# Respacing of the form-making steps over the first four heads, and of the first channel set's load and addition in form_step

A Trainium2 kernel in Tile, reviewed for correctness before it was run.

## The reference

~~~python
import math
import jax, jax.numpy as jnp
from jax import lax
import numpy as np
D_MODEL = 2048
BATCH = 1
SEQ = 256
DEPTH = 1
N_HEADS = 16
QK_NOPE_DIM = 128
ROPE_DIM = 64
V_HEAD_DIM = 128
Q_LORA_RANK = 512
KV_LORA_RANK = 512
MLA_WIDTH = N_HEADS * V_HEAD_DIM
CONV_WIDTH = D_MODEL
CONV_K = 3
ROPE_THETA = 10000.0
RMS_EPS = 1e-6
BLOCK_Q = 128
IN_SPLIT = [
    Q_LORA_RANK,
    KV_LORA_RANK,
    ROPE_DIM,
    MLA_WIDTH,
    CONV_WIDTH,
    CONV_WIDTH,
    CONV_WIDTH,
    CONV_WIDTH,
    D_MODEL,
    D_MODEL,
]
IN_TOTAL = sum(IN_SPLIT)
kernel_name = "hybrid_mla_shortconv_gated_merge"
def _rmsnorm(x, g):
    xf = x.astype(jnp.float32)
    r = lax.rsqrt(jnp.mean(xf * xf, axis=-1, keepdims=True) + RMS_EPS)
    return (xf * r * g.astype(jnp.float32)).astype(x.dtype)
def _rope_tables(positions):
    inv_freq = ROPE_THETA ** (-jnp.arange(0, ROPE_DIM, 2, dtype=jnp.float32) / ROPE_DIM)
    ang = positions.astype(jnp.float32)[..., None] * inv_freq
    return jnp.cos(ang), jnp.sin(ang)
def _apply_rope(x, cos, sin):
    xf = x.astype(jnp.float32)
    x1, x2 = jnp.split(xf, 2, axis=-1)
    out = jnp.concatenate([x1 * cos - x2 * sin, x1 * sin + x2 * cos], axis=-1)
    return out.astype(x.dtype)
def _causal_mla_attention(q_nope, q_rope, k_nope, k_rope, v):
    b, s, h, _ = q_nope.shape
    nb = s // BLOCK_Q
    scale = 1.0 / math.sqrt(QK_NOPE_DIM + ROPE_DIM)
    qn_blocks = q_nope.reshape(b, nb, BLOCK_Q, h, QK_NOPE_DIM).transpose(1, 0, 2, 3, 4)
    qr_blocks = q_rope.reshape(b, nb, BLOCK_Q, h, ROPE_DIM).transpose(1, 0, 2, 3, 4)
    key_pos = jnp.arange(s, dtype=jnp.int32)
    def one_block(args):
        qn, qr, blk = args
        sc = (jnp.einsum('bqhd,bkhd->bhqk', qn, k_nope)
              + jnp.einsum('bqhr,bkr->bhqk', qr, k_rope)).astype(jnp.float32) * scale
        q_pos = blk * BLOCK_Q + jnp.arange(BLOCK_Q, dtype=jnp.int32)
        mask = key_pos[None, :] <= q_pos[:, None]
        sc = jnp.where(mask[None, None], sc, -jnp.inf)
        p = jax.nn.softmax(sc, axis=-1).astype(v.dtype)
        return jnp.einsum('bhqk,bkhd->bqhd', p, v)
    out = lax.map(one_block, (qn_blocks, qr_blocks, jnp.arange(nb, dtype=jnp.int32)))
    return out.transpose(1, 0, 2, 3, 4).reshape(b, s, h, V_HEAD_DIM)
def setup_inputs(seed: int = 0) -> dict:
    key = jax.random.key(seed)
    ks = jax.random.split(key, 16)
    f32 = jnp.float32
    def w(k, shape, fan_in):
        return jax.random.normal(k, shape, f32) * (fan_in ** -0.5)
    def gain(k, n):
        return 1.0 + 0.02 * jax.random.normal(k, (n,), f32)
    x = jax.random.normal(ks[0], (BATCH, SEQ, D_MODEL), f32)
    start = jax.random.randint(ks[1], (BATCH, 1), 0, 1024, dtype=jnp.int32)
    positions = start + jnp.arange(SEQ, dtype=jnp.int32)[None, :]
    return {
        "x": x,
        "positions": positions,
        "pre_norm_g": gain(ks[2], D_MODEL),
        "w_in": w(ks[3], (D_MODEL, IN_TOTAL), D_MODEL),
        "q_a_norm_g": gain(ks[4], Q_LORA_RANK),
        "w_q_b": w(ks[5], (Q_LORA_RANK, N_HEADS * (QK_NOPE_DIM + ROPE_DIM)), Q_LORA_RANK),
        "kv_a_norm_g": gain(ks[6], KV_LORA_RANK),
        "w_kv_b": w(ks[7], (KV_LORA_RANK, N_HEADS * (QK_NOPE_DIM + V_HEAD_DIM)), KV_LORA_RANK),
        "conv_w": w(ks[8], (CONV_K, CONV_WIDTH), CONV_K),
        "w_o_mla": w(ks[9], (MLA_WIDTH, D_MODEL), MLA_WIDTH),
        "w_o_conv": w(ks[10], (CONV_WIDTH, D_MODEL), CONV_WIDTH),
        "w_out": w(ks[11], (D_MODEL, D_MODEL), D_MODEL),
        "post_norm_g": gain(ks[12], D_MODEL),
    }
def reference(x, positions, pre_norm_g, w_in, q_a_norm_g, w_q_b, kv_a_norm_g, w_kv_b,
              conv_w, w_o_mla, w_o_conv, w_out, post_norm_g):
    b, s, _ = x.shape
    cos, sin = _rope_tables(positions)
    for _layer in range(DEPTH):
        h = _rmsnorm(x, pre_norm_g)
        proj = jnp.einsum('bsd,de->bse', h, w_in)
        cuts = [int(c) for c in np.cumsum(IN_SPLIT)[:-1]]
        (q_a, c_kv, k_rope, z_mla, c_in, b_gate, c_gate, z_conv,
         g_mla, g_conv) = jnp.split(proj, cuts, axis=-1)
        q = jnp.einsum('bsr,re->bse', _rmsnorm(q_a, q_a_norm_g), w_q_b)
        q = q.reshape(b, s, N_HEADS, QK_NOPE_DIM + ROPE_DIM)
        q_nope, q_rope = q[..., :QK_NOPE_DIM], q[..., QK_NOPE_DIM:]
        kv = jnp.einsum('bsr,re->bse', _rmsnorm(c_kv, kv_a_norm_g), w_kv_b)
        kv = kv.reshape(b, s, N_HEADS, QK_NOPE_DIM + V_HEAD_DIM)
        k_nope, v = kv[..., :QK_NOPE_DIM], kv[..., QK_NOPE_DIM:]
        q_rope = _apply_rope(q_rope, cos[:, :, None, :], sin[:, :, None, :])
        k_rope = _apply_rope(k_rope, cos, sin)
        attn = _causal_mla_attention(q_nope, q_rope, k_nope, k_rope, v)
        attn = attn.reshape(b, s, MLA_WIDTH) * jax.nn.silu(z_mla)
        y_mla = jnp.einsum('bse,ed->bsd', attn, w_o_mla)
        u = c_gate * c_in
        u_pad = jnp.pad(u, ((0, 0), (CONV_K - 1, 0), (0, 0)))
        conv = sum(conv_w[k] * u_pad[:, k:k + s] for k in range(CONV_K))
        y_conv = jnp.einsum('bse,ed->bsd', b_gate * conv * jax.nn.silu(z_conv), w_o_conv)
        merged = jax.nn.sigmoid(g_mla) * y_mla + jax.nn.sigmoid(g_conv) * y_conv
        out = jnp.einsum('bsd,de->bse', merged, w_out)
        x = x + _rmsnorm(out, post_norm_g)
    return x
_drawn_inputs = setup_inputs
def setup_inputs(seed=0):
    import zlib
    import numpy as np
    out = dict(_drawn_inputs(seed))
    spreads = {}
    factors = {'q_a_norm_g': 8.0, 'kv_a_norm_g': 8.0, 'post_norm_g': 4.103}
    for name, (base, spread) in spreads.items():
        noise = np.random.default_rng([zlib.crc32(name.encode()), seed]).standard_normal(out[name].shape)
        drawn = base * np.exp(spread * noise) if base else spread * noise
        out[name] = __import__('jax').numpy.asarray(drawn.astype(out[name].dtype))
    for name, factor in factors.items():
        out[name] = (out[name] * factor).astype(out[name].dtype)
    return out
~~~

## The kernel before

This version passed the check below.

Parts that the change does not touch are left out, as marked.

~~~python
import math
from contextlib import ExitStack
import numpy as np
import concourse.bass as bass
import concourse.tile as tile
from concourse import mybir
from concourse._compat import with_exitstack
from concourse.masks import make_causal_mask, make_identity
F32 = mybir.dt.float32
F32R = mybir.dt.float32r
I32 = mybir.dt.int32
AF = mybir.ActivationFunctionType
ALU = mybir.AluOpType
PSUM = bass.MemoryType.PSUM
P = 128
S = 256
NT = S // P
D = 2048
KD = D // P
H = 16
DN = 128
DR = 64
DV = 128
R = 512
KR = R // P
HG = 2
NG = H // HG
HV = 4
NV = H // HV
EPS = 1e-6
SCALE = 1.0 / math.sqrt(DN + DR)
MASKED = -3e38
LOWEST = -3.4e38
UNIT = 2048
LINE = 32
HALF = UNIT // 2
SQ = S // 4
XW = S + R
PV = {}
# ... lines 40 to 46 left out
PV_N = _at
# ... lines 48 to 61 left out
FINE = _parts_exact(9, 7)
COARSE = _parts_exact(16, 3)
_terms = [(2.0**29 * c, 0, c) for c in FINE] + [(2.0**14 * c, 1, c) for c in FINE]
TERMS = [(w, c) for m, w, c in sorted(_terms, reverse=True) if m > 2.0**-29]
@with_exitstack
def tile_layer(ctx: ExitStack, tc: tile.TileContext, xw, w0, xb, x, pos, pvec, post_g, wc, wz, wcv, wkr, wqk, wqr, wv, cwr, wsq, out):
# ... lines 68 to 70 left out
    const = ctx.enter_context(tc.tile_pool(name="const", bufs=1))
    top = ctx.enter_context(tc.tile_pool(name="top", bufs=1, side="right"))
    ssq = top.tile([P, NT, LINE // 2], F32, name="ssq")
    part = top.tile([P, LINE], F32, name="part")[:, :NT]
    row_s = [top.tile([P, LINE], F32, name=f"fss{t}")[:, :1] for t in range(NT)]
    row_r = [top.tile([P, LINE], F32, name=f"frr{t}")[:, :1] for t in range(NT)]
    ident = top.tile([P, P], F32, name="ident")
    top.tile([P, 184 - P], F32, name="top_pad")
    wpool = ctx.enter_context(tc.tile_pool(name="wpool", bufs=1))
    psum = ctx.enter_context(tc.tile_pool(name="psum", bufs=1, space=PSUM))
    dram = ctx.enter_context(tc.tile_pool(name="dram", bufs=1, space=bass.MemoryType.DRAM))
# ... lines 82 to 89 left out
    SETS = (1, 2, 3)
    set_unit, set_at = {}, {}
    SLOTS = (
# ... lines 93 to 103 left out
    for h in range(H):
# ... lines 105 to 108 left out
        head = [(h, i) for i in range(4)]
        if h // HV in SETS and h % HV == 1:
            head[2:2] = made[h]
        else:
            head[3:3] = made[h]
        order += (first if h == 0 else []) + head
    for i, j in order:
        if i == "z":
            u_gate[j // 4][j % 4] = add(wz[j // 4, j % 4])
        elif i in ("a", "r", "v"):
            u_grp[i, j] = add({"a": wqk, "r": wqr, "v": wv}[i][j], R if i == "r" else UNIT)
        elif i // 4 in SETS and i % 4 < 2:
            v = i // 4
            block = {"q": wcv[4 * v], "p": wcv[4 * v + 1]}
# ... lines 123 to 132 left out
    PART = (0, 2, 1, 3)
# ... lines 134 to 153 left out
    def load_raw(i):
# ... lines 155 to 158 left out
        if t is None:
            t = wpool.tile([P, UNIT], F32, name=f"raw{i}", tag="raw", bufs=3)
        if i == 0:
            pieces = [(S, XW, w0), (XW, 2 * XW, xb[0])]
        elif i in (1, 2):
            pieces = [(j * XW, (j + 1) * XW, xb[2 * i - 1 + j]) for j in range(2)]
        elif i in u_first:
            pieces = []
        else:
# ... lines 168 to 178 left out
    def split_unit(i):
# ... lines 180 to 184 left out
        if i == u_kr:
            t = t[:, :w].rearrange("p (k c) -> p k c", k=KD)
            for h in range(2):
                both = wpool.tile([P, HALF], F32R, name=f"whi{i}_{h}", tag="whi", bufs=5)
# ... lines 189 to 194 left out
        if i <= u_qa[-1]:
            hi, lo = (wpool.tile([P, HALF], F32R, name=f"{o}{i}", tag=o, bufs=5) for o in ("whi", "wlo"))
# ... lines 197 to 203 left out
        for h in range(0, w, HALF):
            n = min(HALF, w - h)
            if i == u_out[3, 2]:
                both = spool.tile([P, 2, HALF], F32R, name=f"whl{i}_{h}", tag=LAST[len(last_parts)], bufs=1)
                last_parts.append(both)
                hi, lo = both[:, 0, :], both[:, 1, :]
            else:
                hi = wpool.tile([P, HALF], F32R, name=f"whi{i}_{h}", tag="whi", bufs=5)
                lo = wpool.tile([P, HALF], F32R, name=f"wlo{i}_{h}", tag="wlo", bufs=5)
# ... lines 213 to 236 left out
    def bank(name, tag="mm", bufs=2):
        return psum.tile([P, 512], F32, name=name, tag=tag, bufs=bufs)
# ... lines 239 to 262 left out
    pv = const.tile([P, -(-PV_N // LINE) * LINE + S], F32, name="pv")
# ... lines 264 to 268 left out
    const.tile([P, P], F32, name="place")
    mhalf = const.tile([P, 1], F32, name="mhalf")
    nc.gpsimd.memset(mhalf[:, :], -0.5)
    hpi = const.tile([P, 1], F32, name="hpi")
    nc.gpsimd.memset(hpi[:, :], math.pi / 2)
    warm = const.tile([P, 1], F32, name="warm")
# ... lines 275 to 279 left out
    const.tile([P, LINE - 8 + 112 + P], F32, name="const_pad")
    r_x = const.tile([P, S], F32, name="r_x")
    r_both = const.tile([P, LINE], F32, name="r_both")
# ... lines 283 to 285 left out
    hp = main.enter_context(tc.tile_pool(name="hp", bufs=1, reuse_waits="tile"))
    def both_tile(n, i):
        return hp.tile([P, 4, 2 * S], F32R, name=f"{n}_both{i}", tag=f"both{i}", bufs=1)
# ... lines 289 to 296 left out
    fp = fstack.enter_context(tc.tile_pool(name="fp", bufs=1, side="right"))
    def at_tile(name, v, shape=(P, HALF), dt=F32):
        return fp.tile(list(shape), dt, name=name, tag=f"at{v}", bufs=1)
# ... lines 300 to 302 left out
    cv_f = fp.tile([P, KD // 2, S], F32, name="cv_f")
    def other_half(name, shape, dt):
        return fp.tile(shape, dt, name=name, tag="other", bufs=1)
    x_half = other_half("x_half", [P, UNIT], F32)
    bstack = ctx.enter_context(ExitStack())
    bp = bstack.enter_context(tc.tile_pool(name="bp", bufs=1, side="right"))
    estack = main.enter_context(ExitStack())
    early_pool = estack.enter_context(tc.tile_pool(name="early_pool", bufs=1))
    lstack = ctx.enter_context(ExitStack())
    lp = lstack.enter_context(tc.tile_pool(name="lp", bufs=1, side="right"))
    qa = lp.tile([P, KR, 2 * S], F32R, name="qa")
    ckv = lp.tile([P, KR, 2 * S], F32R, name="ckv")
    cos_t = bp.tile([P, S], F32, name="cos_t")
    sin_t = bp.tile([P, S], F32, name="sin_t")
    kr = bp.tile([P, 2, S], F32R, name="kr")
    mask = bp.tile([P, 3 * P], F32, name="mask")
# ... lines 319 to 324 left out
    room = early_pool.tile([P, 3 * HALF], F32, name="room")
    early[u_qa[3]], early[u_qa[4]] = x_tok[0][:, : 2 * XW], x_half[:, : 2 * XW]
    early[u_qa[5]] = room[:, : 2 * XW]
    def temp(name, shape=(P, S), dt=F32, bufs=2, tag=None):
        tag, n = tag or name.rstrip("0123456789_"), shape[-1]
        if n % LINE == 0:
            return bp.tile(list(shape), dt, name=name, tag=tag, bufs=bufs)
        return bp.tile([P, -(-n // LINE) * LINE], dt, name=name, tag=tag, bufs=bufs)[:, :n]
    def turned(src, via, n, far=None, queue=nc.gpsimd):
# ... lines 334 to 336 left out
        if far is None:
            far = dram.tile([P, P * n], F32, name="far", tag=f"far{n}", bufs=4)[:, :]
# ... lines 339 to 372 left out
    def input_norm():
# ... lines 374 to 381 left out
        far = dram.tile([NT, S // NT], F32, name="far_r")
# ... lines 383 to 466 left out
    def latent_norm(name, pss, then=None):
# ... lines 468 to 476 left out
        far = dram.tile([P, NT * R], F32, name=f"far_{name}")
# ... lines 478 to 545 left out
    def group_a(g, together=False):
# ... lines 547 to 549 left out
        q = narrow([f"qn{g}_{j}" for j in range(HG)], w, 0, qa, ({}, {}) if g else (cv2, cv2))
        in_set = h // 4 in SETS and h % 4 < 2
        kws = (cv2, cv2) if in_set else ({"tag": "y", "bufs": 1}, {"tag": "st", "bufs": 1})
        keys = lambda: narrow([f"kn{g}_{j}" for j in range(HG)], w, HG, ckv, kws)
# ... lines 554 to 608 left out
    def softmax(h, sc, wide_sc, behind):
# ... lines 610 to 627 left out
        def second():
            for t in range(NT):
# ... lines 630 to 633 left out
                )
                if h // HV in SETS and h % HV == 0:
                    tc.keep_in_program_order(now)
            nc.vector.reciprocal(rs[:, :], sm[:, :])
# ... lines 638 to 666 left out
    far_cv, far_m = (
        [dram.tile([P, NT * 512], F32, name=f"far_{n}{g}") for g in range(4)] for n in ("cv", "m")
# ... lines 669 to 695 left out
    def channels(h, i):
        if h // 4 in SETS and h % 4 < 2:
            for what, u in u_head[h][i]:
                set_step(h // 4, what, take(u))
# ... lines 700 to 738 left out
            set_part["3"] = at_tile(f"form3_{at}", at, (P, 4, 2, P), F32R)
        tc.keep_in_program_order(
            nc.sync.dma_start(
                out=form_slot(n).rearrange("p k j c -> p (k j c)").bitcast(F32), in_=far_form[n][:, : 8 * P]
            )
        )
    def split_sum(j, name):
        halves = set_s(j) if name == "V7" else [set_t[:, :HALF], set_t[:, HALF:]]
        parts = []
        for h, half in enumerate(halves):
            hi = wpool.tile([P, HALF], F32R, name=f"chi{j}_{name}_{h}", tag="whi", bufs=5)
            lo = wpool.tile([P, HALF], F32R, name=f"clo{j}_{name}_{h}", tag="wlo", bufs=5)
            split_act(hi[:, :], lo[:, :], half)
            parts.append((hi, lo))
        if name in ("V5", "V6"):
            set_add(set_t, wcv[4 * j + (name == "V6"), 1])
        return parts
    SET_BANK = {"X": ("x", 1), "Y": ("y", 1), "Z": ("cv", 2), "W": ("cv", 2)}
    def set_bank(j, b):
        if (j, b) not in set_ps:
            tag, bufs = SET_BANK[b]
            set_ps[j, b] = bank(f"set{j}_{b}", tag=tag, bufs=bufs)
        return set_ps[j, b]
    def set_product(j, f, b, w):
        first = (j, b) not in set_ps
        ps = set_bank(j, b)
        for k in range(4):
            if f in ("5", "3", "6", "7"):
                a = [form_slot(f)[:, k, i, :] for i in range(2)]
            else:
                i, t = {"11": (0, 0), "12": (1, 0), "22": (1, 1)}[f]
                a = [x_both[:, 4 * i + k, o + t * P : o + (t + 1) * P] for o in (0, S)]
            product(ps[:, :], a, w(k, 512), first and k == 0, k == 3, **({} if first else {"skip_group_check": True}))
    def set_copy(j, name, b, dst):
        set_res[j, name] = dst
        tc.keep_in_program_order(nc.scalar.activation(dst, set_ps[j, b][:, :], AF.Copy))
    def set_join(dst, a, b, op):
        nc.vector.tensor_tensor(dst, a, b, op=op)
    def set_step(j, what, w):
        if what == "Q1":
            set_product(j, "11", "X", w)
            set_copy(j, "a", "X", temp("cg", (P, 512), bufs=1)[:, :])
            set_form("7")
        elif what == "V5":
            set_product(j, "5", "Z", w)
            set_copy(j, "c", "Z", cv_t(j, 1))
        elif what == "V6":
            set_product(j, "6", "X", w)
            set_copy(j, "b", "X", cv_t(j, 0))
        elif what == "V3":
            set_product(j, "3", "Z", w)
        elif what == "V7":
            set_product(j, "7", "X", w)
            c = set_res[j, "c"]
            set_join(c, c, set_ps[j, "X"][:, :], ALU.subtract)
            set_join(c, set_ps[j, "W"][:, :], c, ALU.add)
        elif what == "Q2":
            set_product(j, "12", "Y", w)
        elif what == "V4":
            set_product(j, "22", "X", w)
        elif what[0] == "q":
            pss = [set_bank(j, "Z"), set_bank(j, "W")]
            quarter(pss, w, what[1], (None, 2), (1, 0) if what[1] == 2 else (0, 1), skip_group_check=True)
            if what[1] == 3:
                b = set_res[j, "b"]
                set_join(b, set_ps[j, "Z"][:, :], b, ALU.subtract)
        else:
            quarter([set_ps[j, "Y"], set_ps[j, "X"]], w, what[1], (None, None), skip_group_check=True)
            if what[1] == 3:
                a, b, c = (set_res[j, n] for n in "abc")
                nc.vector.scalar_tensor_tensor(c, set_ps[j, "X"][:, :], r_sq[:, 1:2], c, op0=ALU.mult, op1=ALU.mult)
                set_join(a, set_ps[j, "Y"][:, :], a, ALU.add)
                nc.vector.scalar_tensor_tensor(b, a, r_sq[:, 0:1], b, op0=ALU.mult, op1=ALU.mult)
    def channels_done(j, n):
        for t in range(NT):
            ps, r = cv_ps["now"][t], r_col[:, t : t + 1]
            w, u = cv_w[:, t, :], cv_t(j, t)
            if n == 0:
                nc.scalar.activation(u, ps[:, :], AF.Copy, scale=r)
            elif n == 1:
                nc.vector.scalar_tensor_tensor(u, ps[:, :], r, u, op0=ALU.mult, op1=ALU.mult)
            elif n == 2:
                nc.scalar.activation(w, ps[:, :], AF.Copy, scale=r)
            else:
                g = temp("cg", (P, 512), bufs=1)
                nc.scalar.activation(g[:, :], ps[:, :], AF.Silu, scale=r)
                nc.vector.tensor_tensor(w, w, g[:, :], op=ALU.mult)
    def channels_join(j, t):
        u, w = cv_t(j, t), cv_w[:, t, :]
        nc.vector.tensor_tensor(u, u, w, op=ALU.mult)
        via = temp("cw", (P, 512), bufs=2) if t else temp("mv2", (P, 512), bufs=1, tag="mv2x")
        go, _ = turned(u, via, 4, far_cv[j][:, 512 * t : 512 * (t + 1)])
        go()
        return lambda: None
    def taps(j, ts, tiles=None):
        def bring(dst, src):
            tc.keep_in_program_order(nc.gpsimd.dma_start(out=dst, in_=src))
        def tap(d):
            cw = temp("cw", (P, 512), bufs=2)
            bring(cw[:, :], cwr[2 - d : 3 - d, 512 * j : 512 * (j + 1)].to_broadcast([P, 512]))
            return cw
        def join(dst, a, b, op):
            tc.keep_in_program_order(nc.vector.tensor_tensor(dst, a, b, op=op))
        both = []
        for i, t in enumerate(ts):
            u, parts = cv_t(j, t), []
            for d in (1, 2):
                m = tiles and tiles[i]
                m = m[d - 1] if m else temp(f"mv{d}", (P, 512), bufs=1, tag=f"mv{d}x")
                if t:
                    bring(m[:d, :], cv_slots[P - d :, j % 2, 0, :])
                else:
                    tc.keep_in_program_order(nc.gpsimd.memset(m[:d, :], 0.0))
                bring(m[d:, :], u[: P - d, :])
                parts.append(m[:, :])
            both.append((u, parts))
        cws = [tap(d) for d in (1, 2)]
        yield
        for u, parts in both:
            for a, cw in zip(parts, cws):
                join(a, a, cw[:, :], ALU.mult)
            join(parts[0], parts[0], parts[1], ALU.add)
        cw = tap(0)
        yield
        for u, parts in both:
            join(u, u, cw[:, :], ALU.mult)
            join(u, u, parts[0], ALU.add)
        yield
    cv_w = bp.tile([P, NT, 512], F32, name="cv_w")
    KH = KD // 2
    FORMS = ("11", "5", "6", "7", "22", "3", "12")
    far_form = {n: dram.tile([P, KH * 2 * P], F32, name=f"far_form{n}") for n in FORMS}
    def make_forms():
        kq = 2
        keep = tc.keep_in_program_order
        area = room[:, :HALF].rearrange("p (i k s) -> p i k s", i=2, k=kq)
        sums_2 = [room[:, HALF + i * S : HALF + (i + 1) * S].rearrange("p (k c) -> p k c", k=kq) for i in range(2)]
        size = kq * 2 * P
        n_form = 0
        set_part["3"] = at_tile("form3_first", 3, (P, 4, 2, P), F32R)
        for c in range(KH // kq):
            for i in range(2):
                hi, lo = (
                    x_both.tiles[c // 2 * 2 + i][:, c % 2 * kq : c % 2 * kq + kq, o : o + S].bitcast(F32) for o in (0, S)
                )
                keep(nc.vector.tensor_tensor(area[:, i], hi, lo, op=ALU.add))
            yield
            a11, a21 = area[:, 0, :, :P], area[:, 0, :, P:]
            a12, a22 = area[:, 1, :, :P], area[:, 1, :, P:]
            v, w = (f[:, :, :] for f in sums_2)
            for n, o, a, b, op in (
                ("5", v, a21, a22, ALU.subtract), ("7", w, a11, a21, ALU.subtract),
                ("6", v, v, a11, ALU.subtract), ("3", w, a12, v, ALU.add),
            ):
                keep(nc.vector.tensor_tensor(o, a, b, op=op))
                if n != "7" and c < 4 // kq:
                    f = form_slot(n)[:, kq * c : kq * (c + 1)]
                    hi, lo = f[:, :, 0, :], f[:, :, 1, :]
                    f = f.bitcast(F32)
                else:
                    at = 3 * HALF // 2 + n_form % 3 * size
                    n_form += 1
                    f = room[:, at : at + size].rearrange("p (k j c) -> p k j c", k=kq, j=2)
                    hi, lo = f[:, :, 0, :].bitcast(F32R), f[:, :, 1, :].bitcast(F32R)
                keep(nc.scalar.activation(hi, o, AF.Copy))
                keep(nc.vector.tensor_tensor(lo, o, hi.bitcast(F32), op=ALU.subtract))
                yield
                to = far_form[n][:, c * size : (c + 1) * size].rearrange("p (k j c) -> p k j c", k=kq, j=2)
                keep(nc.scalar.dma_start(out=to, in_=f))
        while True:
            yield
    def copied_form(u, n):
        i, t = {"11": (0, 0), "12": (1, 0), "22": (1, 1)}[n]
        w = 4 * 2 * P
        part = x_both.tiles[2 * u + i][:, :, :].rearrange("p k (j t c) -> p t k j c", j=2, t=NT)[:, t]
        to = far_form[n][:, u * w : (u + 1) * w].rearrange("p (k j c) -> p k j c", k=4, j=2)
        tc.keep_in_program_order(nc.scalar.dma_start(out=to, in_=part.bitcast(F32)))
    form, sums = {}, {}
    def bring_form(n):
        tc.keep_in_program_order(
            nc.sync.dma_start(
                out=form[n][:, :, :, :].rearrange("p k j c -> p (k j c)").bitcast(F32), in_=far_form[n][:, :]
            )
        )
    form_steps = make_forms()
    tap, coming, ps_by_head = None, [], {}
    def arrive():
        coming.pop(0)()
    def score(h, later=False):
        made_here = scores(h)
        def start():
            second = made_here(bool(later))
            def end():
                ps_by_head[h], come = second()
                coming.append(come)
            return end
        def rest():
            start()()
        return start if later == "two" else rest if later else rest()
    def form_step(h, i):
        if h < 3:
            for _ in range((3, 2, 2)[i] if h < 3 else 1):
                next(form_steps)
        j = h // 4 + 1
        if h % 4 == 3 and j in SETS:
            if i == 0:
                set_load(j)
            elif i == 1:
                set_add_t(j)
            else:
                if j > SETS[0]:
                    set_form("5")
                if j == SETS[-1]:
                    set_form("3", 0)
    far_at = {v: dram.tile([P, HALF], F32, name=f"far_at{v}") for v in (0, 1)}
    m_raw = []
    def turned_unit(far, both, first, tag=None, queue=nc.sync):
        box = []
        def load():
            name = f"turned_{both.name}{first}"
            if tag:
                t = spool.tile([P, UNIT], F32, name=name, tag=tag, bufs=1)
            else:
                t = wpool.tile([P, UNIT], F32, name=name, tag="raw", bufs=3)
            for i, f in enumerate(far):
                tc.keep_in_program_order(queue.dma_start(out=t[:, i * 1024 : (i + 1) * 1024], in_=f[:, :]))
            box.append(t)
            if tag:
                m_raw.append(t)
        def split(i):
            def go(keep=False):
                for t in range(NT):
                    o = i * 1024 + t * 512
                    split_turned(box[0][:, o : o + 512], both[first + i], t, keep)
            return go
        return [[load if i == 0 else None, split(i), None, None] for i in range(len(far))]
    def split_turned(src, both, t, keep=False):
        ts, lo = slice(t * P, (t + 1) * P), slice(t * P + S, (t + 1) * P + S)
        split_act(quarters(both[:, :, ts]), quarters(both[:, :, lo]), by_rows(src, 4), keep)
    class Late(list):
        def __init__(self, name, make):
            list.__init__(self, [None] * 4)
            self.name, self.make = name, make
        def __getitem__(self, i):
            if list.__getitem__(self, i) is None:
                self[i] = self.make(i)
            return list.__getitem__(self, i)
    at_b, cv_b = (Late(n, lambda i, n=n: both_tile(n, i)) for n in ("at", "cv"))
    def split_branch(i):
        for t in range(NT):
            split_turned(at_t(i)[:, t, :], at_b[i], t, True)
    def at_home(i):
        at_now[i] = at_tile(f"at_back{i}", i)
        tc.keep_in_program_order(nc.sync.dma_start(out=at_now[i][:, :], in_=far_at[i][:, :]))
    cv_u = [u for a, b in ((0, 2), (2, 4)) for u in turned_unit(far_cv[a:b], cv_b, a)]
    for h in range(H):
        v, at = divmod(h, HV)
        if h == H - 2:
            estack.close()
            lstack.close()
            mstack = ctx.enter_context(ExitStack())
            fleft = main.enter_context(tc.tile_pool(name="fleft", bufs=1, reuse_waits="tile"))
            form["11"] = fleft.tile([P, KH, 2, P], F32R, name="form_11", tag="f11", bufs=1)
            for u in range(2):
                early[u_first[u]] = sums["rt", u] = fleft.tile([P, UNIT], F32, name=f"first_rt{u}", tag=f"rt{u}", bufs=1)
            mvp = mstack.enter_context(tc.tile_pool(name="mvp", bufs=1))
            tap = taps(3, (1, 0), [[mvp.tile([P, 512], F32, name=f"mv_{d}") for d in (1, 2)], None])
            next(tap)
        if at == 0:
            for i in range(4):
                gates(v, i)
                if v == 0 and i == 0:
                    ckv_come()
                elif v == 0 and i == 1:
                    key_rope()
                elif v == 0 and i == 2:
                    latent_split("qa", qa, "q_g")
                elif v and i == 0:
                    arrive()
                elif v and i == 1:
                    pt = turn(ps_by_head.pop(h - 1))
                elif v and i == 2:
                    o = values(h - 1, pt)
                    next(o)
                    finish_all(make("v", v))
                    scored = score(h, later="two")
                    finish_all(o)
                if v == 2 and i:
                    copied_form(1, ("11", "12", "22")[i - 1])
                if v in SETS and i == 0:
                    set_load_s(v)
                if v in SETS and i == 3:
                    set_add_s(v, 0)
            if not v:
                copied_form(0, "11")
                latent_split("ckv", ckv, "kv_g")
            gates_done(v)
            if v:
                scored = scored()
            if v in SETS:
                set_add_s(v, 1)
        if h == 0:
            ahead(u_grp["r", 0])
            for i, n in zip(first, ("12", "22", None)):
                finish_all(make(*i))
                if n:
                    copied_form(0, n)
        if h in (6, 10):
            tc.keep_in_program_order(nc.sync.dma_start(out=far_at[h // 4 - 1][:, :], in_=at_now[h // 4 - 1][:, :]))
        channels(h, 0)
        if h == H - 1:
            at_home(1)
        if at == 2:
            score(h)
        if v and at == 0:
            scored()
            arrive()
        form_step(h, 0)
        if h == H - 1:
            next(tap)
        if h == 0:
            score(h)
        if at in (1, 3) and h < H - 1:
            arrive()
        if at == 0:
            coming.append(gates_turn(v, 0))
        channels(h, 1)
        if at == 0:
            arrive()
            coming.append(gates_turn(v, 1))
        else:
            pt = turn(ps_by_head.pop(h - 1))
        if h == H - 1:
            split_branch(0)
        if h == H - 2:
            score(h + 1)
        if at == 2 or at == 3 and h < H - 1:
            next(tap)
        if at == 2:
            arrive()
        form_step(h, 1)
        steps = [make(*i, *([at == 3] if i[0] == "a" else [])) for i in made[h]]
        made_first = v in SETS and at == 1
        if made_first:
            for g in steps:
                next(g)
        channels(h, 2)
        form_step(h, 2)
        if h == H - 1:
            split_branch(1)
            bring_form("11")
        if at:
            steps.append(values(h - 1, pt))
        for g in steps[len(made[h]) if made_first else 0 :]:
            next(g)
        if not at:
            arrive()
            if v:
                coming.append(channels_join(v - 1, 0))
        ahead_by_one = at in (0, 2) and h < H - 2
        if ahead_by_one:
            rest = score(h + 1, later=True)
        finish_all(*(steps if made_first else steps[::-1]))
        if h == H - 1:
            pt = turn(ps_by_head.pop(h))
        channels(h, 3)
        if h == H - 2:
            at_home(0)
        if ahead_by_one:
            rest()
        if at > 1 and h < H - 2:
            next(tap)
        while len(coming) > ahead_by_one and h < H - 1:
            arrive()
        if h == H - 1:
            load_raw(done["raw"])
            split_unit(done["split"])
            done.update(raw=done["raw"] + 1, split=done["split"] + 1)
            finish_all(values(h, pt))
            split_branch(3)
        if at == 3:
            coming.append(channels_join(v, 1))
        if at in (1, 2) and h < H - 3:
            tap = taps(v, (2 - at,))
            next(tap)
    coming.append(channels_join(3, 0))
    while coming:
        arrive()
    mstack.close()
    bstack.close()
    fstack.close()
    right = ctx.enter_context(ExitStack())
    wides = right.enter_context(tc.tile_pool(name="wides", bufs=1, side="right", reuse_waits="tile"))
    spool = right.enter_context(tc.tile_pool(name="spool", bufs=1, side="right", reuse_waits="tile"))
    LAST = ("f5", "f6")
    last_parts = []
    def form_tile(pool, n):
        return pool.tile([P, KH, 2, P], F32R, name=f"form_{n}", tag=f"f{n}", bufs=1)
    def sum_tile(name, tag, u):
        pool = fleft if tag == "rt" else spool
        return pool.tile([P, UNIT], F32, name=name, tag=f"{tag}{u}", bufs=1)
    def first_sums(tag):
        for u in range(2):
            sums[tag, u] = sum_tile(f"first_{tag}{u}", tag, u)
    form["5"] = form_tile(spool, "5")
    first_sums("rb")
    for n in ("3", "12"):
        form[n] = form_tile(spool, n)
    first_sums("rc")
    for n in ("6", "7", "22"):
        form[n] = form_tile(spool, n)
    def wide(name, tag, bufs=1):
        return wides.tile([P, 512], F32, name=name, tag=tag, bufs=bufs)
    kept = {}
    def keep(key, t):
        kept[key] = dram.tile([P, 512], F32, name="kept_" + "_".join(map(str, key)))
# ... lines 1155 to 1229 left out
    def paired(i, n, c, combine):
# ... lines 1231 to 1239 left out
        def split(name, u, src, plus, then):
            def go():
# ... lines 1242 to 1248 left out
                for h in range(2):
                    hi = wpool.tile([P, HALF], F32R, name=f"shi{i}_{name}{u}_{h}", tag="whi", bufs=5)
                    lo = wpool.tile([P, HALF], F32R, name=f"slo{i}_{name}{u}_{h}", tag="wlo", bufs=5)
# ... lines 1252 to 1322 left out
    ORDER = ("Q1", "V5", "V6", "V7", "V3", "V4", "Q2")
# ... lines 1324 to 1331 left out
    M_TAGS = ("f7", "f3", "f22", "f12")
    m_b = Late("m", lambda i: spool.tile([P, 4, 2 * S], F32R, name=f"m_both{i}", tag=M_TAGS[i], bufs=1))
# ... lines 1334 to 1355 left out
    def last_fetches():
        area = spool.tile([P, UNIT], F32, name="m3_area", tag="f6", bufs=1)
# ... lines 1358 to 1371 left out
    AHEAD = 8
# ... lines 1373 to 1426 left out
    set_t = spool.tile([P, UNIT], F32, name="set_t", tag="rb0", bufs=1)
# ... lines 1428 to 1432 left out
    def split_set(name, src):
        parts = []
        for h in range(2):
            hi = wpool.tile([P, HALF], F32R, name=f"ohi_{name}_{h}", tag="whi", bufs=5)
            lo = wpool.tile([P, HALF], F32R, name=f"olo_{name}_{h}", tag="wlo", bufs=5)
# ... lines 1438 to 1453 left out
    def form_split(n, src):
        if n in ("5", "7"):
            set_forms["57"] = set_forms.get("57") or spool.tile([P, 2, 4, 2, P], F32R, name="m_form57", tag="rc1", bufs=1)
            f = set_forms["57"][:, "57".index(n)]
        else:
            set_forms["63"] = set_forms.get("63") or spool.tile([P, 2, 4, 2, P], F32R, name="m_form63", tag="rb1", bufs=1)
# ... lines 1460 to 1479 left out
    BANKS = {"X": ("st", 1), "Y": ("o", 1), "Z": ("cv", 2), "W": ("cv", 2)}
# ... lines 1481 to 1495 left out
    def out_block(c, t, ps):
        cs = slice(512 * c, 512 * c + 512)
        junk = op.tile([P, 512], F32, name=f"junk{c}_{t}", tag="junk", bufs=2)
# ... lines 1499 to 1522 left out
    def finish_by_two(t, ps):
# ... lines 1524 to 1528 left out
        dg = op.tile([P, P], F32, name="dg")
        tc.keep_in_program_order(nc.scalar.activation(dg[:, :], ident[:, :], AF.Copy, scale=rr[:, 0:1]))
        o = op.tile([P, 512], F32, name="o_fin")
# ... lines 1532 to 1620 left out
    for j, (_, mm, after) in enumerate(steps):
# ... lines 1622 to 1625 left out
        if j == 4:
            main.close()
            op = ctx.enter_context(tc.tile_pool(name="op", bufs=1))
            xr = op.tile([P, NT, D], F32, name="xr")
            og = op.tile([P, NT, D], F32, name="og")
            gb = op.tile([P, D], F32, name="gb")
            set_7 = op.tile([P, UNIT], F32, name="set_7")
# ... lines 1633 to 1644 left out
def kernel(x, positions, pre_norm_g, w_in, q_a_norm_g, w_q_b, kv_a_norm_g, w_kv_b,
# ... lines 1646 to 1667 left out
    cols = {
        "pre_g": _feat(arr(pre_norm_g)), "q_g": _feat(arr(q_a_norm_g)), "kv_g": _feat(arr(kv_a_norm_g)),
        "freq": np.tile(freq, 4)[:, None],
# ... lines 1671 to 1701 left out
    for name, a in arrays.items():
        ins[f"{name}_dram"] = a
        args.append(
            nc.dram_tensor(f"{name}_dram", a.shape, mybir.dt.from_np(a.dtype), kind="ExternalInput").ap()
        )
    args.append(nc.dram_tensor("out_dram", (S, D), F32, kind="ExternalOutput").ap())
# ... lines 1708 to 1712 left out
~~~

## The change

The change evens out the vector, scalar and DMA work that builds the combined activation forms "5", "7", "6" and "3". Instead of three, two and two generator steps in each of the first three heads, it takes two steps at each of the three points and finishes in the fourth head. Because the forms are built in `room` and now reach into head 3, the load and addition of the first channel set move to the last point of that head. Later sets keep their old places.

~~~diff
--- before.py
+++ after.py
@@ -935,18 +935,19 @@
         def rest():
             start()()
         return start if later == "two" else rest if later else rest()
     def form_step(h, i):
-        if h < 3:
-            for _ in range((3, 2, 2)[i] if h < 3 else 1):
+        if h < 4:
+            for _ in range(2 if h < 3 else (1, 1, 0)[i]):
                 next(form_steps)
         j = h // 4 + 1
         if h % 4 == 3 and j in SETS:
-            if i == 0:
+            late = j == SETS[0]
+            if i == 2 * late:
                 set_load(j)
-            elif i == 1:
+            if i == 1 + late:
                 set_add_t(j)
-            else:
+            if i == 2:
                 if j > SETS[0]:
                     set_form("5")
                 if j == SETS[-1]:
                     set_form("3", 0)
~~~

## The check

The check is the build for the chip, then a run in the instruction-level simulator with its race detector on. The run must end, and the outputs must be finite and agree with the reference within bounds. The ways it can end:

A. it passes
B. a data race: two accesses to the same memory (SBUF, PSUM or DRAM) that nothing orders, a PSUM bank conflict among them
C. a semaphore race: a wait that different increments can meet, or an increment or clear that is not ordered with a wait and can change what the wait sees
D. deadlock or hang: instructions wait on each other for ever, whether the build finds the cycle, the simulator stops, or the run times out
E. NaN or inf turns up in an output or on the way
F. wrong values: finite, but they differ from the reference by more than the check allows
G. a read of memory that was never written or still holds another tile's data, or an access out of bounds
H. the build refuses the kernel: no space, an operand or instruction that the hardware rules do not allow, or a check of the builder such as low-precision accumulation
I. the chip stops the program with an error

## The review, before the run

**Step count of `make_forms` (least trusted).** `KH = KD // 2` is 8 and `kq = 2`, so `for c in range(KH // kq)` makes four trips.

- Each trip yields once after the two `area` sums, and once in each of the four forms. That is 5 yields per trip and 20 before `while True: yield`.
- Inside a form, the yield stands between the arithmetic and the store. After `yield` come `to = far_form[n][...]` and `keep(nc.scalar.dma_start(out=to, in_=f))`. A store is therefore emitted only by the `next` after the one that computed its data.
- Step 20 stops at the yield of form "3" in trip c = 3. Its store needs step 21.

Old calls: (3 + 2 + 2) × 3 = 21, which is exactly enough.

New calls: heads 0 to 2 give 2 × 3 × 3 = 18, and head 3 gives 1 + 1 + 0 = 2, for a total of 20. `if h < 4` blocks any later call, and no other `next(form_steps)` is visible. The last store is never put in the program.

**What that leaves unwritten.** `size = kq * 2 * P = 512`, so the missing store is `far_form["3"][:, 1536:2048]`, the k = 6 and 7 chunks. `far_form` tiles are separate DRAM tiles of 2048 columns, and no other visible code writes form "3".

**Who reads it.**
- The channel sets read only `far_form[n][:, : 8 * P]`, columns 0 to 1023. Those come from c = 0 and 1, so sets 1 to 3 are fine.
- `bring_form` reads `far_form[n][:, :]`, all 2048 columns. The tail allocates `form["3"]` at full `KH` depth, and `ORDER` contains "V3". The calls that bring and use "3" are in omitted lines, but a full-depth tile has no other visible source.
- That DMA would read 512 columns per partition that were never written. The simulator holds NaN there. Dependency tracking cannot help, because there is no write to wait for.

**Reuse of `room`.** The sums use columns 0 to 1023 and 1024 to 1535. The three staging areas fill 1536 to 3071. Ten staged pieces rotate by `n_form % 3`, and each reuse is a tracked overlap with the earlier store. The last piece sits at 1536. Safe.

**Moved set load.** For j = 1, `late` is true. `i == 2 * late` and `i == 1 + late` both hold at i = 2, so `set_load(1)` precedes `set_add_t(1)` in program order, after the last emitted form step at i = 1. If the set area shares `room`, that order is the right one.

For j = 2 and 3, the load is at i = 0, the addition at i = 1 and `set_form` at i = 2, as before. Replacing `elif`/`else` by separate `if`s fires nothing twice.

**First use of the set.** Set 1 is consumed from head 4 through `channels`. The later load costs time, but data dependencies still order it. Look-ahead splitting in omitted code could in principle reach `split_sum` sooner. However, the four gate units of group 1 come first.

**Inputs still alive.** `copied_form(1, ...)` reads `x_both` at head 8, so it outlives the longer generator. `early_pool` closes at head 14.

**Form slots.** c = 0 and 1 finish computing at step 10, in head 1, well before head 4 uses them. `form3_first` still has its first write in head 0.

**Semaphores, PSUM and instruction forms.** No new instruction, bank, dtype or shape appears. Semaphores are generated. The pinned order changes only by moving whole steps, and no cycle is visible.

**Letter choice.** The root event is the read of never-written DRAM by the form "3" fetch. It may instead be reported as NaN downstream, which is the main rival.

Chances: A 7%, B 2%, C 1%, D 3%, E 33%, F 3%, G 49%, H 2%, I 0%.

Forecast: G.

## The result

The version produced NaN or inf.

~~~text
NonfiniteError: far_form3_659 has 65536 nan elements, 25%
~~~

## The repair

A later version passed the same check. Against the failing version:

~~~diff
--- before.py
+++ after.py
@@ -931,19 +931,19 @@
             def end():
                 ps_by_head[h], come = second()
                 coming.append(come)
             return end
         def rest():
             start()()
         return start if later == "two" else rest if later else rest()
     def form_step(h, i):
         if h < 4:
-            for _ in range(2 if h < 3 else (1, 1, 0)[i]):
+            for _ in range(2 if h < 3 else 1):
                 next(form_steps)
         j = h // 4 + 1
         if h % 4 == 3 and j in SETS:
             late = j == SETS[0]
             if i == 2 * late:
                 set_load(j)
             if i == 1 + late:
                 set_add_t(j)
             if i == 2:
~~~

## Why

**The fault.** `make_forms` is a generator whose store comes one step after the arithmetic it belongs to. Inside the loop over the four forms, the `yield` stands before `keep(nc.scalar.dma_start(out=to, in_=f))`. The `next` that computes a piece stops at that `yield`, and only the following `next` issues the store.

**The count.** `KH` is 8 and `kq` is 2, so the outer loop makes four trips. Each trip yields once after the two `area` sums and once per form, which is 5. Four trips give 20 yields. The twentieth is the one in trip c = 3, form "3", the last name in the tuple. Its store needs a twenty-first `next`, which then falls through to `while True: yield`.

- Before the change: (3 + 2 + 2) × 3 = 21 calls.
- In the failing version: `2 if h < 3` gives 2 × 9 = 18, and `(1, 1, 0)[i]` in head 3 gives 2 more, so 20 calls in all.

After call 20 the sum and its hi and lo halves have been computed into `room`, but the DMA that carries them to DRAM is never put in the program. A generator that is not resumed raises no error, so the build has nothing to object to.

**The message.** The missing store would have filled `far_form["3"][:, c * size : (c + 1) * size]` with c = 3 and `size` = 2 × 2 × 128 = 512, that is columns 1536 to 2047. Over 128 partitions this is 65536 elements. The tile is `[P, KH * 2 * P]`, or 128 × 2048 = 262144 elements, and 65536 is 25% of it. The tool names `far_form3_659` with "65536 nan elements, 25%", which agrees in tile, in count and in share. The simulator fills memory that was never written with NaN, so the tile still carried that fill.

**The repair.** One expression changes: `(1, 1, 0)[i]` becomes `1`. Head 3 now takes one step at each of its three points, so the total is 18 + 3 = 21, and the last call issues the last store. The loop over `next(form_steps)` stands above `if i == 2 * late:`, so this store precedes `set_load(1)` in the same call. This is a cure and not a silencing: the missing data are now written, and the bytes are not merely cleared.

**What had nothing to do with it.** The `late` lines, which move `set_load` and `set_add_t` of the first set, are unchanged between the failing version and the later one that passed. Spreading the steps over four heads also stays. Only the total was wrong.

**What is not settled.** The message names the tile and not the instruction at which the check looked. `bring_form` copies all columns of `far_form[n]`, but no call that brings form "3" in the tail is among the lines printed. Whether the report came at that copy or from a look at the tile elsewhere cannot be told. Whether any NaN would have reached the "V3" product is not run.

## On a chip

It would do harm on a chip as well: the store is absent from the program, so a quarter of form "3" in DRAM would hold whatever lay there, and a product that reads it would most likely be wrong with no error raised. This rests on the kernel's code; nothing shown says what unwritten DRAM holds on a chip.

## The review in hindsight

The review named the cause and chose another letter. The deciding step was counting yields against calls and seeing that "A store is therefore emitted only by the `next` after the one that computed its data". That gave 21 needed and 20 made, and it located columns 1536 to 2047 of `far_form["3"]`, a quarter of that tile, which is the share that the tool reported.

The slip is not in tracing the fault to "the read of never-written DRAM by the form "3" fetch" but in taking a refusal of that read to be what the check reports first. The review had itself written "The simulator holds NaN there". Memory that was never written is filled with NaN. `far_form` has one DRAM tile per form name, and in the tile for form "3" columns 1536 to 2047 were never written. So a nonfinite report was the likelier first objection, and E deserved more than G. For its rival outcome the review placed the NaN report "downstream", whereas the message names the DRAM tile itself.

## What to carry to other kernels

When work is spread over a schedule by `next` on a generator, count the yields and the calls whenever the schedule changes, and check that the calls still cover every yield and whatever stands after the last one, and that each store is issued before the code that reads it. Look at what stands after the last `yield`: a store placed there needs one call more than the arithmetic does. A trailing `while True: yield` lets extra calls do nothing, but neither the generator nor, in this case, the build complains about a missing one. A NaN count that is an exact fraction of a tile can point to a whole chunk that was never written. The fraction gives the size of the chunk; which trip is missing has to come from the count of steps.
